# A change to a kernel

A Trainium2 kernel in Tile. Each change is traced through the code before it is run; then its result is given, and at the end why.

## The inputs

From the reference program:

~~~python
D_MODEL = 1024
BATCH = 1
SEQ = 256
DEPTH = 2
BRANCH_WIDTH = 512
N_BRANCHES = 3
SWA_Q_HEADS = 8
SWA_KV_HEADS = 2
SWA_GROUP = SWA_Q_HEADS // SWA_KV_HEADS
SWA_HEAD_DIM = BRANCH_WIDTH // SWA_Q_HEADS
WINDOW = 128
N_BUCKETS = 32
MAX_DISTANCE = 128
CONV_CHANNELS = BRANCH_WIDTH
CONV_WIDTH = 31
MLA_HEADS = 8
MLA_Q_RANK = 256
MLA_KV_RANK = 128
MLA_NOPE_DIM = 64
MLA_ROPE_DIM = 32
MLA_V_DIM = BRANCH_WIDTH // MLA_HEADS
ROPE_THETA = 10000.0
Q_BLOCK = 128
D_FF = 4 * D_MODEL
EPS = 1e-6
NEG_INF = -1e30
IN_SPLIT_SIZES = (
    SWA_Q_HEADS * SWA_HEAD_DIM,
    SWA_KV_HEADS * SWA_HEAD_DIM,
    SWA_KV_HEADS * SWA_HEAD_DIM,
    2 * CONV_CHANNELS,
    MLA_Q_RANK,
    MLA_KV_RANK,
    MLA_ROPE_DIM,
    N_BRANCHES * D_MODEL,
)
IN_COLS = sum(IN_SPLIT_SIZES)
IN_SPLIT_POINTS = tuple(sum(IN_SPLIT_SIZES[: i + 1]) for i in range(len(IN_SPLIT_SIZES) - 1))
GRID_W = 64
CTX_LEN = 256
RET_HEADS = 4
RET_DK = 128
RET_DV = 128
RET_CHUNK = 128
NA_HEADS = 8
def setup_inputs(seed=0):
    out = dict(first_inputs(seed))
    for name, value in second_inputs(seed + 1).items():
        if name != "x":
            out[name + "_2"] = value
    return out
def setup_inputs(seed=0):
    import zlib
    import numpy as np
    out = dict(_drawn_inputs(seed))
    spreads = {}
    factors = {'swa_sinks': 7.705,
     'g_q_norm': 8.0,
     'g_kv_norm': 4.817,
     'b_dw': 2.871,
     'b_conv_ln': 5.753,
     'ctx_2': 3.421,
     'b_mod_2': 5.042,
     'ab_log_decay_2': 28.64,
     'ab_rpb_2': 64.0,
     'pool_scale_2': 5.812,
     'moe_b_r1_2': 40.706,
     'moe_b_r2_2': 46.406}
    for name, (base, spread) in spreads.items():
        noise = np.random.default_rng([zlib.crc32(name.encode()), seed]).standard_normal(out[name].shape)
        drawn = base * np.exp(spread * noise) if base else spread * noise
        out[name] = jnp.asarray(drawn.astype(out[name].dtype))
    for name, factor in factors.items():
        out[name] = (out[name] * factor).astype(out[name].dtype)
    return out
~~~

## The kernel

This version passes the check below. Parts that the changes do not touch are left out, as marked.

~~~python
import math
from contextlib import ExitStack
import numpy as np
import concourse.bass as bass
import concourse.tile as tile
from concourse import mybir
F32 = mybir.dt.float32
F32R = mybir.dt.float32r
BF16 = mybir.dt.bfloat16
I32 = mybir.dt.int32
AF = mybir.ActivationFunctionType
ALU = mybir.AluOpType
AX = mybir.AxisListType
# ... lines 14 to 16 left out
D = 1024
# ... lines 18 to 36 left out
    k2 = np.arange(256)[None, :]
# ... lines 38 to 49 left out
    k2 = np.arange(256)[None, :]
# ... lines 51 to 54 left out
    off, parts, o = {}, [], 0
# ... lines 56 to 58 left out
        off[n] = (o, a.shape[1])
# ... lines 60 to 63 left out
    off, o = {}, 0
    for n, w in items:
        off[n] = (o, w)
# ... lines 67 to 80 left out
ALPHA = 4 ** 0.25
# ... lines 82 to 147 left out
    w1 = np.asarray(i["moe_w_r1_2"])
    w2 = np.asarray(i["moe_w_r2_2"]).transpose(0, 2, 1, 3).reshape(2, D, 32)
# ... lines 150 to 152 left out
    pw = np.asarray(i["pool_w_2"])[0]
# ... lines 154 to 173 left out
PA_W = [("gmix", 16), ("gmlp", 16), ("gfin", 8), ("sink", 16), ("gq", 4), ("gkv", 2), ("taps", 248),
# ... lines 175 to 214 left out
class K:
# ... lines 216 to 218 left out
    def dump(self, name, ap):
        if name in self.dbg:
            self.nc.sync.dma_start(self.dbg[name], ap)
    def pool(self, st, name, bufs=1, **kw):
        return st.enter_context(self.tc.tile_pool(name=name, bufs=bufs, reuse_waits="tile", **kw))
    def const(self, pool, items, name, key, eng=None):
        off, a = pack(items)
# ... lines 226 to 230 left out
        hi = self.whp.tile([128, 2048], F32R, name="wh")
        nc.scalar.copy(hi, raw)
        lo = self.wlp.tile([128, 2048], F32R, name="wl")
        nc.vector.tensor_sub(lo, raw, hi.bitcast(F32))
        return hi, lo
    def load_w(self, src, split=True):
# ... lines 237 to 239 left out
    def mm3(self, ps, wh, wl, xh, xl, start, stop):
        nc = self.nc
        nc.tensor.matmul(ps, wh, xh, start=start, stop=False, skip_group_check=True)
        nc.tensor.matmul(ps, wh, xl, start=False, stop=False, skip_group_check=True)
        nc.tensor.matmul(ps, wl, xh, start=False, stop=stop, skip_group_check=True)
    def mmt(self):
        return self.pmm.tile([128, 2, 256], F32, name="mm")
    def smt(self):
        return self.psm.tile([128, 512], F32, name="sm")
    def proj(self, srcs, x, blocks=4, width=512, kh=4, banks=None, k0=0, last=True):
        banks = banks or [self.mmt() for _ in range(blocks // 2)]
        for s, src in enumerate(srcs):
# ... lines 252 to 264 left out
        for s, src in enumerate(srcs):
# ... lines 266 to 277 left out
    def b2(r, n=2):
        return r[:, None, :].to_broadcast([128, n, 256])
    def split_to(self, src, scale=None, hi=None, lo=None):
        nc = self.nc
        if scale is None:
            nc.scalar.copy(hi, src)
            nc.vector.tensor_sub(lo, src, hi.bitcast(F32))
        else:
            nc.scalar.mul(hi, src, scale)
            nc.vector.scalar_tensor_tensor(lo, src, scale, hi.bitcast(F32), op0=ALU.mult, op1=ALU.subtract)
# ... lines 288 to 292 left out
        for _ in range(iters):
# ... lines 294 to 297 left out
    def s256(self, name, bufs=1):
        return self.sp.tile([128, 256], F32, name=name, bufs=bufs)
# ... lines 300 to 302 left out
        self.pmod = self.pool(self.ctx, "pmod", 1, space=PSUM)
        self.psm = self.pool(self.ctx, "psm", 3, space=PSUM)
        self.pmd = self.pool(self.ctx, "pmd", 1, space=PSUM)
        self.xT = self.cp.tile([128, 8, 256], F32, name="xT")
# ... lines 307 to 309 left out
        self.ident, self.ones = ck("ident"), ck("ones")
    def open_ab(self):
        st = self.sab = ExitStack()
# ... lines 313 to 315 left out
        self.hp = self.pool(st, "hp", 1)
        self.sp = self.pool(st, "sp", 1)
# ... lines 318 to 320 left out
        st = self.sa = ExitStack()
# ... lines 322 to 326 left out
    def a4(self, name, tag, bufs, shape=(128, 4, 256), dt=F32):
# ... lines 328 to 361 left out
        st = ExitStack()
# ... lines 363 to 404 left out
            oh = tp.tile([128, 4, 512], BF16, name="oh", bufs=2)
# ... lines 406 to 424 left out
        hi = self.hp.tile([128, 8, 256], F32R, name="xgh")
        lo = self.hp.tile([128, 8, 256], F32R, name="xgl")
# ... lines 427 to 434 left out
        ps = self.smt()
# ... lines 436 to 446 left out
    def layer_a(self, l):
# ... lines 448 to 456 left out
        C, P = self.C, self.P
# ... lines 458 to 462 left out
        nc.scalar.activation(ug, ug, AF.Tanh, scale=0.5)
# ... lines 464 to 470 left out
        ps = self.smt()
# ... lines 472 to 483 left out
        ps = self.proj([t["wcq"][l]], xg, blocks=2, width=256, kh=8)[0]
# ... lines 485 to 487 left out
        for b, ps in enumerate(banks):
# ... lines 489 to 532 left out
        for _ in mods:
            pass
        zh = self.hp.tile([128, 8, 256], F32R, name="xgh")
        zl = self.hp.tile([128, 8, 256], F32R, name="xgl")
# ... lines 537 to 549 left out
        live = set(range(len(gens)))
# ... lines 551 to 562 left out
        mx, nm, den, rd, es = sm8("mx"), sm8("nm"), sm8("den"), sm8("rd"), sm8("es")
# ... lines 564 to 601 left out
        yh, yl = self.ytile("yah"), self.ytile("yal")
# ... lines 603 to 606 left out
            yps = self.pmd.tile([128, 512], F32, name="md")
# ... lines 608 to 627 left out
        sq = self.ring("sqc", (128, 3, 256))
        nc.scalar.activation(sq, cc, AF.Square)
        ps = self.smt()
# ... lines 631 to 638 left out
        for hp in range(4):
# ... lines 640 to 658 left out
        for hp in range(4):
# ... lines 660 to 669 left out
        yh, yl = self.ytile("ych"), self.ytile("ycl")
# ... lines 671 to 673 left out
            yps = self.pmd.tile([128, 4, 128], F32, name="md")
# ... lines 675 to 690 left out
        acc = self.a4("cacc", "cacc", 1)
# ... lines 692 to 704 left out
        ps = self.smt()
        for c in range(4):
            nc.tensor.matmul(ps[:, 0:256], self.ones, acc[:, c, :], start=(c == 0), stop=(c == 3))
        mu = self.s256("mr")
        nc.vector.tensor_scalar(mu, ps[:, 0:256], 1.0 / 512, None, op0=ALU.mult)
        nc.vector.tensor_sub(acc, acc, self.b2(mu, 4))
        sq = self.ring("csq")
        nc.scalar.activation(sq, acc, AF.Square)
        ps = self.smt()
# ... lines 714 to 723 left out
        nc.scalar.activation(sq, acc, AF.Tanh, scale=0.5)
        nc.vector.scalar_tensor_tensor(acc, sq, 1.0, acc, op0=ALU.add, op1=ALU.mult)
        yh, yl = self.ytile("ybh"), self.ytile("ybl")
        self.split_to(acc, 0.5, hi=yh, lo=yl)
# ... lines 728 to 731 left out
        acc = [self.smt() for _ in range(3)] + [self.pmd.tile([128, 512], F32, name="md")]
# ... lines 733 to 754 left out
        ps = self.mmt()
# ... lines 756 to 777 left out
        nc.scalar.activation(sg, cv, AF.Tanh, scale=0.5)
        nc.vector.scalar_tensor_tensor(sg, sg, 1.0, cv, op0=ALU.add, op1=ALU.mult)
        sc = self.cp.tile([128, 8, 32], F32, name="sc32")
# ... lines 781 to 788 left out
            ps = self.pmod.tile([128, 512], F32, name="mod")
# ... lines 790 to 797 left out
            pt = self.pmod.tile([128, 512], F32, name="mod")
# ... lines 799 to 812 left out
        st = self.sbx = ExitStack()
# ... lines 814 to 866 left out
    def ctx_part(self):
# ... lines 868 to 873 left out
        src = lambda c: [t["wab"][c, h] for h in range(2)]
        kc, vc, kd = (self.n4(n, (128, 2, 512)) for n in ("kc", "vc", "kd"))
        for b, ps in enumerate(self.rows_proj(src(0), x)):
            nc.vector.tensor_copy(kc[:, b, :], ps)
        for b, ps in enumerate(self.rows_proj(src(1), x)):
            nc.vector.tensor_copy(vc[:, b, :], ps)
        wd = self.sp.tile([128, 2, 2, 4], F32, name="cdec")
# ... lines 881 to 887 left out
        for d in range(2):
# ... lines 889 to 891 left out
            for h in range(4):
                for b in range(2):
                    nc.tensor.matmul(ps[:, h * 128:(h + 1) * 128], kd[:, b, h * 128:(h + 1) * 128],
                                     vc[:, b, h * 128:(h + 1) * 128], start=(b == 0), stop=(b == 1),
                                     skip_group_check=True)
            nc.scalar.copy(self.St[:, d].rearrange("p h e -> p (h e)"), ps)
        self.nkc = self.pb.tile([128, 4, 256], F32, name="nkc")
        for b, ps in enumerate(self.proj(src(2), x)):
            nc.vector.tensor_copy(self.nkc[:, 2 * b:2 * b + 2, :], ps)
        self.nvc = self.pb.tile([128, 2, 512], F32, name="nvc")
        for b, ps in enumerate(self.rows_proj(src(3), x)):
            nc.vector.tensor_copy(self.nvc[:, b, :], ps)
    def rope_x(self, banks, dst, tab):
        nc = self.nc
        c, s = self.CB(tab + "c"), self.CB(tab + "s")
        for b, ps in enumerate(banks):
            o = dst[:, 2 * b:2 * b + 2, :]
            tmp = self.mp()
# ... lines 910 to 913 left out
    def mixer(self):
        nc, t = self.nc, self.t
        m = self.mc[0]
        hi = self.hp.tile([128, 8, 256], F32R, name="xgh")
        lo = self.hp.tile([128, 8, 256], F32R, name="xgl")
        x = lambda part, k: (hi, lo)[part][:, k, :]
        self.modulated(lambda k: self.xT[:, k, :], m[:, 0:8], m[:, 8:16], lambda k: x(0, k), lambda k: x(1, k))
        nc.vector.tensor_scalar(self.xT, self.xT, ALPHA, None, op0=ALU.mult)
        src = lambda c: [t["wab"][c, h] for h in range(2)]
        nqT = self.n4("nqT")
        for b, ps in enumerate(self.proj(src(6), x)):
            nc.vector.tensor_copy(nqT[:, 2 * b:2 * b + 2, :], ps)
        nkT = self.n4("nkT")
        for b, ps in enumerate(self.proj(src(2), x)):
            nc.vector.tensor_copy(nkT[:, 2 * b:2 * b + 2, :], ps)
        nv = self.n4("nv", (128, 2, 512))
        for b, ps in enumerate(self.rows_proj(src(3), x)):
# ... lines 931 to 934 left out
        def g_ret():
            rq, rk = self.n4("rq"), self.n4("rk")
            rv, rg = self.n4("rv", (128, 2, 512)), self.n4("rg", (128, 2, 512))
            self.rope_x(self.proj(src(4), x), rq, "q")
            yield
            self.rope_x(self.proj(src(0), x), rk, "k")
            yield
            for b, ps in enumerate(self.rows_proj(src(1), x)):
                nc.vector.tensor_copy(rv[:, b, :], ps)
            yield
            for b, ps in enumerate(self.rows_proj(src(5), x)):
                tg = self.mp((128, 512))
                nc.scalar.activation(tg, ps, AF.Tanh, scale=0.5)
                nc.vector.scalar_tensor_tensor(rg[:, b, :], tg, 1.0, ps, op0=ALU.add, op1=ALU.mult)
            yield
            out["ret"] = yield from self.retention(rq, rk, rv, rg)
        self.weave([(g_na(), 18), (g_ret(), 12), (iter(()), 1)])
        for c in range(2):
            banks = None
            for s, key in ((1, "na"), (0, "ret")):
                y = out[key]
                banks = self.proj([t["wabo"][c, s]], lambda part, k: y[part][:, k, :], banks=banks, k0=4 * (1 - s),
                                  last=(s == 0))
            for b in range(4):
# ... lines 959 to 987 stand in the diff
        yh, yl = yt("nah"), yt("nal")
        s8 = lambda n: self.sp.tile([128, 8], F32, name=n, bufs=2)
        for blk in range(2):
            yps = self.pmd.tile([128, 4, 128], F32, name="md")
            den, mx, nm, rd = s8("den"), s8("mx"), s8("nm"), s8("rd")
            for h in range(8):
                pr = slice((h % 2) * 64, (h % 2) * 64 + 64)
                hc = slice(h, h + 1)
                q = nqT[pr, h // 2, blk * 128:(blk + 1) * 128]
                ps = self.smt()
                nc.tensor.matmul(ps[:, 0:256], q, nkT[pr, h // 2, :], start=True, stop=True)
                nc.tensor.matmul(ps[:, 256:512], q, self.nkc[pr, h // 2, :], start=True, stop=True)
                P = self.ptp.tile([128, 512], F32, name="nP", tag="PT")
# ... lines 1001 to 1003 left out
                nc.vector.tensor_reduce(mx[:, hc], P, axis=AX.X, op=ALU.max)
                nc.vector.tensor_scalar(nm[:, hc], mx[:, hc], -1.0, None, op0=ALU.mult)
                nc.scalar.activation(P, P, AF.Exp, bias=nm[:, hc], accum_out=den[:, hc])
                nc.vector.reciprocal(rd[:, hc], den[:, hc])
                nc.vector.tensor_scalar(P, P, rd[:, hc], None, op0=ALU.mult)
                pt = self.smt()
                for kt in range(4):
                    nc.tensor.transpose(pt[:, kt * 128:(kt + 1) * 128], P[:, kt * 128:(kt + 1) * 128], self.ident)
                sb = self.pb.tile([128, 4, 128], F32, name="nPT", bufs=2)
                nc.scalar.copy(sb.rearrange("p a b -> p (a b)"), pt)
                for kt in range(4):
                    v = nv[:, kt, h * 64:(h + 1) * 64] if kt < 2 else self.nvc[:, kt - 2, h * 64:(h + 1) * 64]
                    nc.tensor.matmul(yps[pr, h // 2, :], v, sb[:, kt, :], start=(kt == 0), stop=(kt == 3),
                                     skip_group_check=True)
                yield
            sl = slice(blk * 128, (blk + 1) * 128)
            self.split_to(yps, hi=yh[:, :, sl], lo=yl[:, :, sl])
        return yh, yl
    def retention(self, rq, rk, rv, rg):
        nc, CB = self.nc, self.CB
        o, sq = self.n4("oret", (128, 2, 512)), self.n4("gsq", (128, 2, 512))
        ops = [self.mmt().rearrange("p a b -> p (a b)") for _ in range(2)]
        for h in range(4):
# ... lines 1027 to 1031 left out
            for d in range(2):
                nc.scalar.activation(qd[:, d, :], CB("qpos")[:, d * 256:(d + 1) * 256], AF.Exp,
                                     scale=self.lg[:, d * 4 + h:d * 4 + h + 1])
            nc.vector.tensor_mul(qd, qd, self.b2(rq[:, h, :]))
            for b in range(2):
                tk = slice(b * 128, (b + 1) * 128)
                out = ops[b][:, h * 128:(h + 1) * 128]
                for j in range(2):
                    nc.tensor.matmul(out, att[:, j, tk], rv[:, j, h * 128:(h + 1) * 128], start=(j == 0), stop=False,
                                     skip_group_check=True)
                for d in range(2):
                    nc.tensor.matmul(out, qd[:, d, tk], self.St[:, d, h, :], start=False, stop=(d == 1),
                                     skip_group_check=True)
            yield
        mu, va, r = (self.sp.tile([128, 8], F32, name=n) for n in ("gmu", "gva", "gr"))
        for b in range(2):
            nc.scalar.copy(o[:, b, :], ops[b])
        o8 = o.rearrange("p b (h e) -> p (b h) e", h=4)
        nc.vector.tensor_reduce(mu, o8, axis=AX.X, op=ALU.add)
        nc.vector.tensor_scalar(mu, mu, 1.0 / 128, None, op0=ALU.mult)
        nc.vector.tensor_sub(o8, o8, mu[:, :, None].to_broadcast([128, 8, 128]))
        nc.scalar.activation(sq, o, AF.Square)
        nc.vector.tensor_reduce(va, sq.rearrange("p b (h e) -> p (b h) e", h=4), axis=AX.X, op=ALU.add)
# ... lines 1055 to 1057 left out
        nc.vector.tensor_mul(o8, o8, r[:, :, None].to_broadcast([128, 8, 128]))
        nc.vector.scalar_tensor_tensor(o, o, 0.5, rg, op0=ALU.mult, op1=ALU.mult)
        yh, yl = self.n4("rth", dt=F32R), self.n4("rtl", dt=F32R)
        for b in range(2):
            ps = self.smt().rearrange("p (a b) -> p a b", a=4)
            for h in range(4):
                nc.tensor.transpose(ps[:, h, :], o[:, b, h * 128:(h + 1) * 128], self.ident)
            sl = slice(b * 128, (b + 1) * 128)
            self.split_to(ps, hi=yh[:, :, sl], lo=yl[:, :, sl])
        return yh, yl
    def pool_prep(self):
        nc, t = self.nc, self.t
        self.plh = self.trp.tile([128, 4, 512], F32R, name="plwh", tag="trl")
        self.pll = []
        for g in range(4):
            raw = self.hdp.tile([128, 512], F32, name="plw", tag="hT")
            nc.gpsimd.dma_start(raw, t["poolw"][:, g * 512:(g + 1) * 512])
# ... lines 1075 to 1100 stand in the diff
            for s in range(g):
                w = 2 ** s
                n = self.hdp.tile([128, 2, 272], F32, name="pls", tag="th")
                nc.vector.tensor_add(n[:, :, lo + w:hi - w], b[:, :, lo:hi - 2 * w], b[:, :, lo + 2 * w:hi])
# ... lines 1105 to 1132 stand in the diff
        for b in range(2):
# ... lines 1134 to 1237 stand in the diff
                    k = k2 * 2 + kk
# ... lines 1239 to 1265 stand in the diff
                        nc.tensor.matmul(ps[e * 64:(e + 1) * 64, :], x[:, k, c0:c0 + 64],
                                         wts[l, p][j][e][k // 4][:, (k % 4) * 512:(k % 4 + 1) * 512], start=(k == 0),
                                         stop=(k == 7), skip_group_check=True)
                outs.append(ps)
            g, u = outs
            th = self.hdp.tile([128, 512], F32, name="th")
            hd = self.hdp.tile([128, 512], F32, name="hd")
            nc.scalar.activation(th, g, AF.Tanh, scale=0.5)
            V.scalar_tensor_tensor(th, th, 1.0, g, op0=ALU.add, op1=ALU.mult)
            V.scalar_tensor_tensor(hd.rearrange("p (k a) -> p a k", k=4), th.rearrange("p (a k) -> p a k", k=4), 0.5,
# ... lines 1276 to 1288 stand in the diff
                        nc.tensor.matmul(ps[e * 64:(e + 1) * 64, :], hT[:, k, e * 64:(e + 1) * 64],
                                         wts[l, p][2][e][k // 2][:, o:o + 512], start=(k == 0), stop=(k == 3),
# ... lines 1291 to 1297 stand in the diff
                    o = acc[dd // 2][:, dd % 2, :]
                    nc.tensor.matmul(o, yh[:, cs], sct[p], start=(p == 0 and dd % 2 == 0), stop=False, skip_group_check=True)
# ... lines 1300 to 1312 stand in the diff
                                   op0=ALU.mult, op1=ALU.add)
    def loads(self, l, p):
        t = self.t
        def load(src, k):
            w = []
            v = src.rearrange("(p k) c -> p k c", k=k)
            for h in range(2):
                wt = self.mwp.tile([128, 2048], F32, name="mw")
                self.nc.sync.dma_start(wt.rearrange("p (k c) -> p k c", k=k // 2), v[:, h * k // 2:(h + 1) * k // 2, :])
                w.append(wt)
            return w
        self.wts[l, p] = [[load(t[n][l, 2 * p + e], k) for e in range(2)] for n, k in (("wg", 8), ("wu", 8), ("wdn2", 4))]
    def open_mw(self):
        st = self.smw = ExitStack()
        self.mwp = self.pool(st, "mwp", 12, side="right")
        self.wts = {}
    def open_c(self):
        st = self.sc = ExitStack()
        pc = self.pool(st, "pc")
        self.CC = self.const(pc, consts_c(), "cc", "cC", self.nc.gpsimd)
        self.wr = pc.tile([128, 2, 8, 36], F32, name="wr")
# ... lines 1334 to 1388 stand in the diff
        po, pw = offsets(PA_W)
        pa = self.cp.tile([128, pw], F32, name="ppa")
        nc.scalar.dma_start(pa, t["pA"])
        bo, bw = offsets(PB_W)
        pb = self.cp.tile([128, bw], F32, name="ppb")
        nc.gpsimd.dma_start(pb, t["pB"])
        self.P = lambda n: pa[:, po[n][0]:po[n][0] + po[n][1]]
        self.PB = lambda n: pb[:, bo[n][0]:bo[n][0] + bo[n][1]]
        self.mc = [self.cp.tile([128, 48], F32, name="mc0"), self.cp.tile([128, 48], F32, name="mc1")]
        self.mctx = self.cp.tile([128, 16], F32, name="mctx")
    def run(self, out):
        nc = self.nc
        self.params()
        self.setup()
        self.open_ab()
        for l in range(2):
            self.layer_a(l)
# ... lines 1406 to 1411 stand in the diff
                                           op0=ALU.mult, op1=ALU.mult)
        self.dump("xf", self.xT)
        self.ctx_part()
        self.mixer()
# ... lines 1416 to 1436 stand in the diff
def build(tc, t, out):
    with ExitStack() as ctx:
        k = K(tc, ctx, t)
        k.run(out)
# ... lines 1441 to 1454 left out
~~~

## The check

Each version is built for the chip and then run in the instruction-level simulator with its race detector on. The run must end, and the outputs must be finite and agree with the reference within bounds. A version can fail by a data race, a semaphore race, a deadlock, NaN or inf, wrong values, a read of memory that it has not written, or a refusal by the build. The simulator fills memory that was never written with NaN and refuses most reads of bytes that still belong to an earlier tile. Tile gives a tile its slot at its first write; tiles of one tag take their slots in the order in which the code first writes them, while other ready work may be reordered; a deadlock over slots is found when the kernel is built.

## Change 1, to the kernel above

~~~diff
--- before.py
+++ after.py
@@ -959,29 +959,60 @@
                 kk = c * 4 + b
                 nc.vector.scalar_tensor_tensor(self.xT[:, kk, :], banks[b // 2][:, b % 2, :], m[:, 16 + kk:17 + kk],
                                                self.xT[:, kk, :], op0=ALU.mult, op1=ALU.add)
-    def post_norm(self, i, j):
+    def affines(self):
+        nc = self.nc
+        g, b = self.PB("lng"), self.PB("lnb")
+        self.aff = {}
+        for i, j, m, o in ((0, 0, 0, 24), (0, 1, 1, 0), (1, 0, 1, 24)):
+            c = (i * 2 + j) * 8
+            gs, bs = g[:, c:c + 8], b[:, c:c + 8]
+            sh, sc = self.mc[m][:, o:o + 8], self.mc[m][:, o + 8:o + 16]
+            t = self.cp.tile([128, 4, 8], F32, name=f"aff{i}{j}")
+            nc.vector.tensor_scalar(t[:, 0, :], gs, ALPHA, None, op0=ALU.mult)
+            nc.vector.tensor_scalar(t[:, 1, :], bs, ALPHA, None, op0=ALU.mult)
+            nc.vector.tensor_mul(t[:, 2, :], gs, sc)
+            nc.vector.tensor_mul(t[:, 3, :], bs, sc)
+            nc.vector.tensor_add(t[:, 3, :], t[:, 3, :], sh)
+            self.aff[i, j] = t
+    def post_norm(self, i, j, mod=None, out=None):
         nc, ha = self.nc, self.xT
         ps = self.smt()
         for k in range(8):
             nc.tensor.matmul(ps[:, 0:256], self.ones, ha[:, k, :], start=(k == 0), stop=(k == 7))
-        mu = self.s256("mr")
-        nc.vector.tensor_scalar(mu, ps[:, 0:256], 1.0 / D, None, op0=ALU.mult)
-        ps = self.smt()
+        ps2 = self.smt()
         for h in range(4):
             sl = slice(2 * h, 2 * h + 2)
-            nc.vector.tensor_sub(ha[:, sl, :], ha[:, sl, :], self.b2(mu))
+            nc.vector.scalar_tensor_tensor(ha[:, sl, :], self.b2(ps[:, 0:256]), -1.0 / D, ha[:, sl, :], op0=ALU.mult,
+                                           op1=ALU.add)
             sq = self.mp()
             nc.scalar.activation(sq, ha[:, sl, :], AF.Square)
             for k in range(2):
-                nc.tensor.matmul(ps[:, 0:256], self.ones, sq[:, k, :], start=(h + k == 0), stop=(h == 3 and k == 1))
+                nc.tensor.matmul(ps2[:, 0:256], self.ones, sq[:, k, :], start=(h + k == 0), stop=(h == 3 and k == 1))
         r, v = self.s256("mr"), self.s256("v")
-        nc.vector.tensor_scalar(v, ps[:, 0:256], 1.0 / D, 1e-5, op0=ALU.mult, op1=ALU.add)
+        nc.vector.tensor_scalar(v, ps2[:, 0:256], 1.0 / D, 1e-5, op0=ALU.mult, op1=ALU.add)
         self.rsqrt(r, v, 256)
-        g, b = self.PB("lng"), self.PB("lnb")
+        if mod is None:
+            g, b = self.PB("lng"), self.PB("lnb")
+            for k in range(8):
+                c = (i * 2 + j) * 8 + k
+                nc.vector.scalar_tensor_tensor(ha[:, k, :], ha[:, k, :], g[:, c:c + 1], r, op0=ALU.mult, op1=ALU.mult)
+                nc.scalar.activation(ha[:, k, :], ha[:, k, :], AF.Identity, bias=b[:, c:c + 1])
+                if k % 2:
+                    eng = nc.sync if k % 4 == 1 else nc.gpsimd
+                    eng.dma_start(out[:, k - 1:k + 1, :], ha[:, k - 1:k + 1, :])
+            return
+        a = self.aff[i, j]
+        for h in range(4):
+            sl = slice(2 * h, 2 * h + 2)
+            nc.vector.tensor_mul(ha[:, sl, :], ha[:, sl, :], self.b2(r))
+            for k in (2 * h, 2 * h + 1):
+                if k % 2:
+                    nc.scalar.activation(mod(k), ha[:, k, :], AF.Identity, bias=a[:, 3, k:k + 1], scale=a[:, 2, k:k + 1])
+                else:
+                    nc.vector.tensor_scalar(mod(k), ha[:, k, :], a[:, 2, k:k + 1], a[:, 3, k:k + 1], op0=ALU.mult,
+                                            op1=ALU.add)
         for k in range(8):
-            c = (i * 2 + j) * 8 + k
-            nc.vector.scalar_tensor_tensor(ha[:, k, :], ha[:, k, :], g[:, c:c + 1], r, op0=ALU.mult, op1=ALU.mult)
-            nc.scalar.activation(ha[:, k, :], ha[:, k, :], AF.Identity, bias=b[:, c:c + 1])
+            nc.scalar.activation(ha[:, k, :], ha[:, k, :], AF.Identity, bias=a[:, 1, k:k + 1], scale=a[:, 0, k:k + 1])
     def na(self, nqT, nkT, nv):
         nc = self.nc
         yt = lambda n: self.pb.tile([128, 4, 256], F32R, name=n, tag="nay", bufs=2)
@@ -1075,26 +1106,23 @@
             lo = self.yp.tile([128, 512], F32R, name="plwl", tag="yh" if g < 2 else "yl")
             self.split_to(raw, hi=self.plh[:, g, :], lo=lo)
             self.pll.append(lo)
-        self.prc = self.scp.tile([128, 4, 256], F32, name="prc", tag="prc", bufs=1)
-        nc.gpsimd.dma_start(self.prc.rearrange("p g t -> p (g t)"), t["cP"])
+        self.prc = self.xs()[:, 0:4, :]
+        nc.gpsimd.dma_start(self.prc, t["cP"].rearrange("p (g t) -> p g t", g=4))
         self.pls2 = self.sp.tile([128, 8], F32, name="pls2")
         nc.vector.tensor_mul(self.pls2, self.PB("psc"), self.mc[1][:, 16:24])
+        self.plp = []
+        for g in range(4):
+            hp = self.hdp.tile([128, 2, 272], F32, name="plp", bufs=4)
+            nc.gpsimd.memset(hp[:, :, 0:8], 0.0)
+            nc.gpsimd.memset(hp[:, :, 264:272], 0.0)
+            self.plp.append(hp)
     def pool_mixer(self):
         nc, ha = self.nc, self.xT
-        m = self.mc[1]
-        hp = self.dmp.tile([128, 8, 272], F32, name="plp", tag="Dm")
-        nc.gpsimd.memset(hp[:, :, 0:8], 0.0)
-        nc.gpsimd.memset(hp[:, :, 264:272], 0.0)
         zh = self.trp.tile([128, 8, 256], F32R, name="plzh", tag="trh")
         zl = self.xsp.tile([128, 8, 256], F32R, name="plzl", tag="xs")
-        wt = lambda g, k, b: (self.plh[:, g, k * 256 + b * 128:k * 256 + b * 128 + 128],
-                              self.pll[g][:, k * 256 + b * 128:k * 256 + b * 128 + 128])
         for g in range(4):
             gs = slice(2 * g, 2 * g + 2)
-            for k in (2 * g, 2 * g + 1):
-                nc.vector.tensor_scalar(hp[:, k, 8:264], ha[:, k, :], m[:, 8 + k:9 + k], m[:, k:k + 1], op0=ALU.mult,
-                                        op1=ALU.add)
-            a = hp[:, gs, :]
+            a = self.plp[g]
             b = self.hdp.tile([128, 2, 272], F32, name="pls", tag="th")
             nc.vector.tensor_add(b[:, :, 1:272], a[:, :, 0:271], a[:, :, 1:272])
             lo, hi = 1, 272
@@ -1105,28 +1133,25 @@
                 lo, hi, b = lo + w, hi - w, n
             z = self.hdp.tile([128, 2, 256], F32, name="plz", tag="hd")
             nc.vector.tensor_mul(z, b[:, :, 8:264], self.prc[:, g, None, :].to_broadcast([128, 2, 256]))
-            nc.vector.tensor_sub(z, z, hp[:, gs, 8:264])
+            nc.vector.tensor_sub(z, z, a[:, :, 8:264])
             self.split_to(z, hi=zh[:, gs, :], lo=zl[:, gs, :])
             ps = self.mmt()
             for b in range(2):
                 for k in range(2):
-                    wh, wl = wt(g, k, b)
-                    self.mm3(ps[:, b, :], wh, wl, zh[:, 2 * g + k, :], zl[:, 2 * g + k, :], start=(k == 0 and b == 0),
-                             stop=(k == 1))
-            nc.vector.tensor_scalar(ha[:, gs, :], ha[:, gs, :], ALPHA, None, op0=ALU.mult)
+                    cs = slice(k * 256 + b * 128, k * 256 + b * 128 + 128)
+                    self.mm3(ps[:, b, :], self.plh[:, g, cs], self.pll[g][:, cs], zh[:, 2 * g + k, :], zl[:, 2 * g + k, :],
+                             start=(k == 0 and b == 0), stop=(k == 1))
             for b in range(2):
                 kk = 2 * g + b
                 nc.vector.scalar_tensor_tensor(ha[:, kk, :], ps[:, b, :], self.pls2[:, kk:kk + 1], ha[:, kk, :],
                                                op0=ALU.mult, op1=ALU.add)
-    def moe(self, l):
+    def xs(self):
+        return self.xsp.tile([128, 8, 256], F32, name="xs")
+    def moe(self, l, tT):
         nc, t, CC, tc = self.nc, self.t, self.CC, self.tc
+        V = nc.vector
         m = self.mc[l]
-        xs = lambda: self.xsp.tile([128, 8, 256], F32, name="xs")
-        tT = xs()
-        for k in range(8):
-            nc.vector.tensor_scalar(tT[:, k, :], self.xT[:, k, :], m[:, 32 + k:33 + k], m[:, 24 + k:25 + k], op0=ALU.mult,
-                                    op1=ALU.add)
-        nc.vector.tensor_scalar(self.xT, self.xT, ALPHA, None, op0=ALU.mult)
+        flat = lambda ps: ps.rearrange("p a b -> p (a b)")
         lgt = self.sp.tile([128, 2, 36], F32, name="lgt")
         ps = self.mmt()
         wr = self.wr[:, l]
@@ -1134,104 +1159,90 @@
             for k in range(8):
                 nc.tensor.matmul(ps[:, b, 0:36], tT[:, k, b * 128:(b + 1) * 128], wr[:, k, :], start=(k == 0), stop=(k == 7))
         br = self.PB("br")[:, l * 36:(l + 1) * 36]
-        nc.vector.tensor_add(lgt, ps[:, :, 0:36], br[:, None, :].to_broadcast([128, 2, 36]))
+        V.tensor_add(lgt, ps[:, :, 0:36], br[:, None, :].to_broadcast([128, 2, 36]))
+        sm = lambda name, n: self.sp.tile([128, 2, n], F32, name=name)
+        bc = lambda a, n: a.to_broadcast([128, 2, n])
+        iota = CC("iota")[:, None, :]
+        def first_max(x, n, name):
+            mx, oh, ix, mi = sm(name + "m", 1), sm(name + "o", n), sm("ix", 32)[:, :, 0:n], sm("mi", 1)
+            V.tensor_reduce(mx, x, axis=AX.X, op=ALU.max)
+            V.tensor_tensor(oh, x, bc(mx, n), op=ALU.is_ge)
+            V.scalar_tensor_tensor(ix, oh, -64.0, bc(iota[:, :, 0:n], n), op0=ALU.mult, op1=ALU.add)
+            V.tensor_reduce(mi, ix, axis=AX.X, op=ALU.min)
+            V.tensor_tensor(oh, ix, bc(mi, n), op=ALU.is_equal)
+            return mx, oh
+        gm, og = first_max(lgt[:, :, 0:4], 4, "g")
+        off = sm("off", 4)
+        V.tensor_scalar(off, og, -1.0, 1.0e38, op0=ALU.add, op1=ALU.mult)
+        le = sm("le", 32)
+        for b in range(2):
+            V.tensor_tensor(le[:, b].rearrange("p (g e) -> p g e", g=4), lgt[:, b, 4:36].rearrange("p (g e) -> p g e", g=4),
+                            off[:, b, :, None].to_broadcast([128, 4, 8]), op=ALU.add)
+        v1, o1 = first_max(le, 32, "a")
+        V.scalar_tensor_tensor(le, o1, -3.0e38, le, op0=ALU.mult, op1=ALU.add)
+        v2, o2 = first_max(le, 32, "b")
+        A = sm("selA", 32)
+        V.tensor_add(A, o1, o2)
+        ps = flat(self.mmt())
+        nc.tensor.matmul(ps[:, 0:32], CC("tri"), A[:, 0], start=True, stop=True)
+        nc.tensor.matmul(ps[:, 32:64], CC("tri"), A[:, 1], start=True, stop=False)
+        nc.tensor.matmul(ps[:, 32:64], self.ones, A[:, 0], start=False, stop=True)
+        nc.tensor.matmul(ps[:, 64:96], self.ones, A[:, 0], start=True, stop=False)
+        nc.tensor.matmul(ps[:, 64:96], self.ones, A[:, 1], start=False, stop=True)
+        pos = sm("pos", 32)
+        V.tensor_scalar(pos, A, -1.0, 1000.0, op0=ALU.add, op1=ALU.mult)
+        V.tensor_add(pos, pos, ps[:, 0:64].rearrange("p (b e) -> p b e", b=2))
+        dms = [None] * 8
+        def dispatch(q):
+            d = self.dmp.tile([128, 2, 4, 64], F32R, name="Dm")
+            for b in range(2):
+                V.tensor_tensor(d[:, b], CC("iota")[:, None, 0:64].to_broadcast([128, 4, 64]),
+                                pos[:, b, 4 * q:4 * q + 4, None].to_broadcast([128, 4, 64]), op=ALU.is_equal)
+            dms[q] = d
+        dispatch(0)
         trh = self.trp.tile([128, 2, 1024], F32R, name="trh")
         trl = self.trp.tile([128, 2, 1024], F32R, name="trl")
         for b in range(2):
             for c in range(2):
-                ps = self.mmt().rearrange("p a b -> p (a b)")
+                pr = flat(self.mmt())
                 for k in range(4):
-                    nc.tensor.transpose(ps[:, k * 128:(k + 1) * 128], tT[:, c * 4 + k, b * 128:(b + 1) * 128], self.ident)
-                iv = ps.rearrange("p (a k) -> p k a", k=8)
+                    nc.tensor.transpose(pr[:, k * 128:(k + 1) * 128], tT[:, c * 4 + k, b * 128:(b + 1) * 128], self.ident)
+                iv = pr.rearrange("p (a k) -> p k a", k=8)
                 oh = trh[:, b].rearrange("p (k a) -> p k a", k=8)[:, :, c * 64:(c + 1) * 64]
                 ol = trl[:, b].rearrange("p (k a) -> p k a", k=8)[:, :, c * 64:(c + 1) * 64]
                 nc.scalar.copy(oh, iv)
-                nc.vector.tensor_sub(ol, iv, oh.bitcast(F32))
-        V = nc.vector
-        sm = lambda name, n: self.sp.tile([128, 2, n], F32, name=name)
-        bc = lambda a, n: a.to_broadcast([128, 2, n])
-        i8 = CC("iota")[:, None, 0:8]
-        lgg, lge = lgt[:, :, 0:4], lgt[:, :, 4:36]
-        def first_max(x, n, name):
-            mx, oh, ix, mi = sm(name + "m", 1), sm(name + "o", n), sm(name + "i", n), sm(name + "j", 1)
-            V.tensor_reduce(mx, x, axis=AX.X, op=ALU.max)
-            V.tensor_tensor(oh, x, bc(mx, n), op=ALU.is_ge)
-            V.scalar_tensor_tensor(ix, oh, -64.0, bc(i8[:, :, 0:n], n), op0=ALU.mult, op1=ALU.add)
-            V.tensor_reduce(mi, ix, axis=AX.X, op=ALU.min)
-            V.tensor_tensor(oh, ix, bc(mi, n), op=ALU.is_equal)
-            return mx, oh
-        gm, og = first_max(lgg, 4, "g")
-        ge = sm("ge", 4)
-        V.tensor_sub(ge, lgg, bc(gm, 4))
+                V.tensor_sub(ol, iv, oh.bitcast(F32))
+        ge, gs, w1, w2 = sm("ge", 4), sm("gs", 1), sm("w1", 1), sm("w2", 1)
+        V.tensor_sub(ge, lgt[:, :, 0:4], bc(gm, 4))
         nc.scalar.activation(ge, ge, AF.Exp)
-        gs = sm("gs", 1)
         V.tensor_reduce(gs, ge, axis=AX.X, op=ALU.add)
         V.reciprocal(gs, gs)
-        le, tmp = sm("le", 8), sm("let", 8)
-        V.tensor_mul(le, lge[:, :, 0:8], bc(og[:, :, 0:1], 8))
-        for g in range(1, 4):
-            V.tensor_mul(tmp, lge[:, :, g * 8:g * 8 + 8], bc(og[:, :, g:g + 1], 8))
-            V.tensor_add(le, le, tmp)
-        v1, o1 = first_max(le, 8, "a")
-        le2 = sm("le2", 8)
-        V.scalar_tensor_tensor(le2, o1, -3.0e38, le, op0=ALU.mult, op1=ALU.add)
-        v2, o2 = first_max(le2, 8, "b")
-        w2, w1 = sm("w2", 1), sm("w1", 1)
         V.tensor_sub(w2, v2, v1)
         nc.scalar.activation(w2, w2, AF.Exp)
         V.tensor_scalar(w1, w2, 1.0, None, op0=ALU.add)
         V.reciprocal(w1, w1)
         V.tensor_mul(w1, w1, gs)
         V.tensor_mul(w2, w2, w1)
-        sel8, wt8 = sm("sel8", 8), sm("wt8", 8)
-        V.tensor_add(sel8, o1, o2)
-        V.tensor_mul(wt8, o1, bc(w1, 8))
-        V.tensor_mul(tmp, o2, bc(w2, 8))
-        V.tensor_add(wt8, wt8, tmp)
-        A, comb = self.sp.tile([128, 2, 32], F32, name="selA"), self.sp.tile([128, 2, 32], F32, name="comb")
-        for b in range(2):
-            ob = og[:, b, :, None].to_broadcast([128, 4, 8])
-            V.tensor_mul(A[:, b].rearrange("p (g e) -> p g e", g=4), sel8[:, b, None, :].to_broadcast([128, 4, 8]), ob)
-            V.tensor_mul(comb[:, b].rearrange("p (g e) -> p g e", g=4), wt8[:, b, None, :].to_broadcast([128, 4, 8]), ob)
-        ps = self.mmt().rearrange("p a b -> p (a b)")
-        nc.tensor.matmul(ps[:, 0:32], CC("tri"), A[:, 0], start=True, stop=True)
-        nc.tensor.matmul(ps[:, 32:64], CC("tri"), A[:, 1], start=True, stop=False)
-        nc.tensor.matmul(ps[:, 32:64], self.ones, A[:, 0], start=False, stop=True)
-        nc.tensor.matmul(ps[:, 64:96], self.ones, A[:, 0], start=True, stop=False)
-        nc.tensor.matmul(ps[:, 64:96], self.ones, A[:, 1], start=False, stop=True)
-        pos = self.sp.tile([128, 2, 32], F32, name="pos")
-        V.tensor_scalar(pos, A, -1.0, 1000.0, op0=ALU.add, op1=ALU.mult)
-        V.tensor_add(pos, pos, ps[:, 0:64].rearrange("p (b e) -> p b e", b=2))
+        comb = sm("comb", 32)
+        V.tensor_mul(comb, o1, bc(w1, 32))
+        V.tensor_mul(o2, o2, bc(w2, 32))
+        V.tensor_add(comb, comb, o2)
+        ov = sm("ov", 32)
+        V.scalar_tensor_tensor(ov, pos, 63.5, comb, op0=ALU.is_ge, op1=ALU.mult)
         cnt = self.sp.tile([128, 1], F32, name="cnt")
         V.tensor_reduce(cnt, ps[:, 64:96], axis=AX.X, op=ALU.max)
         cnti = self.sp.tile([128, 1], I32, name="cnti")
         V.tensor_copy(cnti, cnt)
-        Dm = self.dmp.tile([128, 2, 32, 64], F32R, name="Dm")
-        for b in range(2):
-            V.tensor_tensor(Dm[:, b], CC("iota")[:, None, 0:64].to_broadcast([128, 32, 64]),
-                            pos[:, b, :, None].to_broadcast([128, 32, 64]), op=ALU.is_equal)
-        self.dump(f"comb{l}", comb)
-        ov = self.sp.tile([128, 2, 32], F32, name="ov")
-        V.scalar_tensor_tensor(ov, pos, 63.5, comb, op0=ALU.is_ge, op1=ALU.mult)
-        rv = nc.values_load(cnti[0:1, 0:1], min_val=0, max_val=256)
-        with tc.If(rv > 64):
-            self.overflow(l, ov, tT)
         acc = [self.smt() for _ in range(3)] + [self.pmd.tile([128, 512], F32, name="md")]
         acc = [a.rearrange("p (a b) -> p a b", a=2) for a in acc]
-        Df = Dm.bitcast(F32)
-        wsl = self.sp.tile([128, 16], F32, name="wsl")
-        pw = self.mmt().rearrange("p a b -> p (a b)")
-        for p in range(16):
-            for b in range(2):
-                nc.tensor.matmul(pw[:, 2 * p:2 * p + 2], Df[:, b, 2 * p:2 * p + 2, :].rearrange("p e s -> p (e s)"),
-                                 comb[:, b, 2 * p:2 * p + 2], start=(b == 0), stop=(b == 1))
-        pv = pw[:, 0:32].rearrange("p (a c) -> p a c", c=2)
-        V.tensor_copy(wsl[0:64, :], pv[0:64, :, 0])
-        V.tensor_copy(wsl[64:128, :], pv[64:128, :, 1])
         xsel = [None] * 8
         sct = [None] * 16
+        wsl = [None] * 16
         def gather(q):
-            x = xs()
+            if q:
+                dispatch(q)
+            x = self.xs()
+            d = dms[q].rearrange("p b e s -> p b (e s)")
             for k2 in range(4):
                 ps = self.pmod.tile([128, 2, 256], F32, name="mod")
                 for kk in range(2):
@@ -1239,27 +1250,37 @@
                     n = 0
                     for tr in (trh, trl):
                         for b in range(2):
-                            nc.tensor.matmul(ps[:, kk, :], tr[:, b, k * 128:(k + 1) * 128],
-                                             Dm[:, b, 4 * q:4 * q + 4, :].rearrange("p e s -> p (e s)"),
+                            nc.tensor.matmul(ps[:, kk, :], tr[:, b, k * 128:(k + 1) * 128], d[:, b],
                                              start=(kk == 0 and n == 0), stop=(n == 3), skip_group_check=True)
                             n += 1
-                nc.scalar.copy(x[:, 2 * k2:2 * k2 + 2, :], ps)
+                if k2 % 2:
+                    V.tensor_copy(x[:, 2 * k2:2 * k2 + 2, :], ps)
+                else:
+                    nc.scalar.copy(x[:, 2 * k2:2 * k2 + 2, :], ps)
             xsel[q] = x
+        def scatter(q):
+            d = dms[q].bitcast(F32).rearrange("p b e s -> p b (e s)")
             for pp in range(2):
                 p = 2 * q + pp
+                cs = slice(pp * 128, pp * 128 + 128)
                 ps = self.pmod.tile([128, 2, 256], F32, name="mod")
                 for b in range(2):
-                    nc.tensor.transpose(ps[:, 0, b * 128:(b + 1) * 128],
-                                        Df[:, b, 2 * p:2 * p + 2, :].rearrange("p e s -> p (e s)"), self.ident)
+                    nc.tensor.transpose(ps[:, 0, b * 128:(b + 1) * 128], d[:, b, cs], self.ident)
+                for b in range(2):
+                    nc.tensor.matmul(ps[:, 1, 0:2], d[:, b, cs], comb[:, b, 2 * p:2 * p + 2], start=(b == 0), stop=(b == 1),
+                                     skip_group_check=True)
                 s = self.scp.tile([128, 256], F32R, name="sct")
-                nc.vector.tensor_copy(s, ps[:, 0, :])
-                sct[p] = s
+                w = self.scp.tile([128, 1], F32, name="wsl")
+                V.tensor_copy(s, ps[:, 0, :])
+                V.tensor_copy(w[0:64], ps[0:64, 1, 0:1])
+                V.tensor_copy(w[64:128], ps[64:128, 1, 1:2])
+                sct[p], wsl[p] = s, w
         wts = self.wts
         def gateup(p):
             x = xsel[p // 2]
             outs = []
             for j in range(2):
-                ps = self.mmt().rearrange("p a b -> p (a b)")
+                ps = flat(self.mmt())
                 for k in range(8):
                     for e in range(2):
                         c0 = (p % 2) * 128 + e * 64
@@ -1276,13 +1297,13 @@
                                    u.rearrange("p (a k) -> p a k", k=4), op0=ALU.mult, op1=ALU.mult)
             return hd
         def down(p, hd):
-            ps = self.mmt().rearrange("p a b -> p (a b)")
+            ps = flat(self.mmt())
             for k in range(4):
                 nc.tensor.transpose(ps[:, k * 128:(k + 1) * 128], hd[:, k * 128:(k + 1) * 128], self.ident)
             hT = self.hdp.tile([128, 4, 128], F32, name="hT")
             nc.scalar.copy(hT.rearrange("p a b -> p (a b)"), ps)
             for half in range(2):
-                ps = self.mmt().rearrange("p a b -> p (a b)")
+                ps = flat(self.mmt())
                 for k in range(4):
                     for e in range(2):
                         o = (k % 2) * 1024 + half * 512
@@ -1291,7 +1312,7 @@
                                          skip_group_check=True)
                 yh = self.yp.tile([128, 512], F32R, name="yh")
                 yl = self.yp.tile([128, 512], F32R, name="yl")
-                self.split_to(ps, wsl[:, p:p + 1], hi=yh, lo=yl)
+                self.split_to(ps, wsl[p], hi=yh, lo=yl)
                 for d in range(4):
                     dd = half * 4 + d
                     cs = slice(d * 128, (d + 1) * 128)
@@ -1300,13 +1321,20 @@
                     nc.tensor.matmul(o, yl[:, cs], sct[p], start=False, stop=(p == 15), skip_group_check=True)
         gather(0)
         prev = gateup(0)
+        scatter(0)
         for p in range(1, 16):
             if p % 2 == 0:
                 gather(p // 2)
             self.loads(l, p)
             cur = gateup(p)
             down(p - 1, prev)
+            if p % 2 == 0:
+                scatter(p // 2)
             prev = cur
+            if p == 5:
+                rv = nc.values_load(cnti[0:1, 0:1], min_val=0, max_val=256)
+                with tc.If(rv > 64):
+                    self.overflow(l, ov, trh, trl)
         down(15, prev)
         for k in range(8):
             V.scalar_tensor_tensor(self.xT[:, k, :], acc[k // 2][:, k % 2, :], m[:, 40 + k:41 + k], self.xT[:, k, :],
@@ -1334,55 +1362,65 @@
         self.nc.gpsimd.dma_start(self.wr.rearrange("p l k c -> p (l k c)"), self.t["wr"])
         self.xsp = self.pool(st, "xsp", 2)
         self.trp = self.pool(st, "trp", 1)
-        self.dmp = self.pool(st, "dmp", 1)
-        self.scp = self.pool(st, "scp", 3)
+        self.dmp = self.pool(st, "dmp", 2)
+        self.scp = self.pool(st, "scp", 4)
         self.hdp = self.pool(st, "hdp", 2)
         self.yp = self.pool(st, "yp", 2)
         self.sp = self.pool(st, "sp3", 1)
         self.ptp = self.pool(st, "ptp3", 2)
-    def overflow(self, l, ov, tT):
+    def overflow(self, l, ov, trh, trl):
         nc, t, tc = self.nc, self.t, self.tc
         V = nc.vector
         m = self.mc[l]
-        ps = self.mmt().rearrange("p a b -> p (a b)")
+        flat = lambda ps: ps.rearrange("p a b -> p (a b)")
+        ps = flat(self.mmt())
         for b in range(2):
             nc.tensor.transpose(ps[0:32, b * 128:(b + 1) * 128], ov[:, b, :], self.ident)
         ovT = self.yp.tile([32, 256], F32, name="ovT", tag="yh")
         V.tensor_copy(ovT, ps[0:32, 0:256])
         nc.sync.dma_start(t["scr_ov"], ovT)
+        tT = self.xs()
+        for k in range(8):
+            ps = self.mmt()
+            for b in range(2):
+                o = ps[:, 0, b * 128:(b + 1) * 128]
+                cs = slice(k * 128, (k + 1) * 128)
+                nc.tensor.matmul(o, trh[:, b, cs].bitcast(F32), self.ident, start=True, stop=False)
+                nc.tensor.matmul(o, trl[:, b, cs].bitcast(F32), self.ident, start=False, stop=True)
+            V.tensor_copy(tT[:, k, :], ps[:, 0, :])
         with tc.For_i(0, 32, 1) as i:
             row = self.yp.tile([128, 256], F32, name="ovr", tag="yh")
             nc.sync.dma_start(row, t["scr_ov"][bass.ds(i, 1), :].broadcast_to([128, 256]))
-            acc = [self.smt() for _ in range(3)] + [self.pmd.tile([128, 512], F32, name="md")]
-            acc = [a.rearrange("p (a b) -> p a b", a=2) for a in acc]
+            hid = [self.hdp.tile([128, 2, 256], F32, name="ohd", tag="hd") for _ in range(2)]
             for c in range(4):
-                cs = slice(c * 128, (c + 1) * 128)
                 pg = self.mmt()
                 for j, src in enumerate((t["wg"], t["wu"])):
-                    w = self.hdp.tile([128, 4, 128], F32, name="ow", tag="th")
+                    v = src[l, bass.ds(i, 1), :, c * 128:(c + 1) * 128].rearrange("o (p k) c -> p (o k) c", k=8)
                     for kh in range(2):
-                        if kh:
-                            w = self.hdp.tile([128, 4, 128], F32, name="ow", tag="th")
-                        nc.sync.dma_start(w, src[l, bass.ds(i, 1), kh * 512:(kh + 1) * 512, cs].rearrange(
-                            "o (k p) c -> p (o k) c", p=128))
+                        w = self.hdp.tile([128, 4, 128], F32, name="ow", tag="hT")
+                        nc.sync.dma_start(w, v[:, kh * 4:kh * 4 + 4, :])
                         for k in range(4):
                             nc.tensor.matmul(pg[:, j, :], w[:, k, :], tT[:, kh * 4 + k, :], start=(j + kh + k == 0),
                                              stop=(kh == 1 and k == 3), skip_group_check=True)
-                th = self.hdp.tile([128, 256], F32, name="oth", tag="hd")
+                h = hid[c // 2][:, c % 2, :]
+                th = self.hdp.tile([128, 256], F32, name="oth", tag="th")
                 nc.scalar.activation(th, pg[:, 0, :], AF.Tanh, scale=0.5)
                 V.scalar_tensor_tensor(th, th, 1.0, pg[:, 0, :], op0=ALU.add, op1=ALU.mult)
                 V.scalar_tensor_tensor(th, th, 0.5, pg[:, 1, :], op0=ALU.mult, op1=ALU.mult)
-                V.tensor_mul(th, th, row)
-                for d in range(2):
-                    wd = self.hdp.tile([128, 512], F32, name="owd", tag="hT")
-                    nc.sync.dma_start(wd, t["wdn2"][l, bass.ds(i, 1), cs, d * 512:(d + 1) * 512].rearrange("o p c -> (o p) c"))
-                    for k in range(4):
-                        dd = d * 4 + k
-                        nc.tensor.matmul(acc[dd // 2][:, dd % 2, :], wd[:, k * 128:(k + 1) * 128], th,
-                                         start=(c == 0 and dd % 2 == 0), stop=(c == 3), skip_group_check=True)
-            for k in range(8):
-                V.scalar_tensor_tensor(self.xT[:, k, :], acc[k // 2][:, k % 2, :], m[:, 40 + k:41 + k], self.xT[:, k, :],
-                                       op0=ALU.mult, op1=ALU.add)
+                V.tensor_mul(h, th, row)
+            for d in range(4):
+                ps = self.mmt()
+                for c in range(4):
+                    wd = self.hdp.tile([128, 256], F32, name="owd", tag="hT")
+                    nc.sync.dma_start(wd, t["wdn2"][l, bass.ds(i, 1), c * 128:(c + 1) * 128, d * 256:(d + 1) * 256].rearrange(
+                        "o p c -> (o p) c"))
+                    for k in range(2):
+                        nc.tensor.matmul(ps[:, k, :], wd[:, k * 128:(k + 1) * 128], hid[c // 2][:, c % 2, :],
+                                         start=(c == 0 and k == 0), stop=(c == 3), skip_group_check=True)
+                for k in range(2):
+                    dd = d * 2 + k
+                    V.scalar_tensor_tensor(self.xT[:, dd, :], ps[:, k, :], m[:, 40 + dd:41 + dd], self.xT[:, dd, :],
+                                           op0=ALU.mult, op1=ALU.add)
     def params(self):
         nc, t = self.nc, self.t
         self.cp = self.pool(self.ctx, "const")
@@ -1406,6 +1444,7 @@
         self.sa.close()
         self.open_b()
         self.decay_tables()
+        self.affines()
         r = self.rms_stat(self.s256("mr"), self.mp)
         for k in range(8):
             nc.vector.scalar_tensor_tensor(self.xT[:, k, :], self.xT[:, k, :], self.P("gfin")[:, k:k + 1], r,
@@ -1416,21 +1455,19 @@
         self.sbx.close()
         self.open_mw()
         self.loads(0, 0)
-        self.post_norm(0, 0)
-        self.dump("xmix", self.xT)
         self.sab.close()
         self.open_c()
-        self.moe(0)
+        tT = self.xs()
+        self.post_norm(0, 0, lambda k: tT[:, k, :])
+        self.moe(0, tT)
         self.loads(1, 0)
         self.pool_prep()
-        self.post_norm(0, 1)
-        self.dump("h0", self.xT)
+        self.post_norm(0, 1, lambda k: self.plp[k // 2][:, k % 2, 8:264])
         self.pool_mixer()
-        self.post_norm(1, 0)
-        self.dump("hp", self.xT)
-        self.moe(1)
-        self.post_norm(1, 1)
-        nc.sync.dma_start(out, self.xT)
+        tT2 = self.xs()
+        self.post_norm(1, 0, lambda k: tT2[:, k, :])
+        self.moe(1, tT2)
+        self.post_norm(1, 1, out=out)
         self.sc.close()
         self.smw.close()
 _SCRATCH = [("scr_bk", (49152,), BF16), ("scr_bias", (8, 49152), F32), ("scr_ov", (32, 256), F32)]
~~~

### Trace

1. The diff, in order.
- `affines`: three `[128, 4, 8]` tiles in `cp`, combining `lng`, `lnb`, `mc`.
- `post_norm`: a second `smt` bank, mean taken straight from PSUM, three output forms (DMA to `out`, `mod(k)`, ALPHA-scaled `xT`).
- `pool_prep`/`pool_mixer`: `prc` moves to tag `xs`; four `plp` tiles; padding memsets move.
- `moe`: 32-wide routing, per-quarter `Dm` (bufs 2), `wsl` in `scp` (bufs 4), `scatter` split from `gather`, and the overflow `If` moved to the end of trip p == 5.
- `overflow`: takes `trh, trl`, rebuilds `tT` in tag `xs`, accumulates in `mmt`, adds `hid`, two tiles of tag `hd`.
- `run`: `open_c` precedes the first `post_norm`; `tT` tiles are passed in.

2. `affines`. With xhat the normalised value, `mod` should be (xhat·g + b)·sc + sh. `t[:, 2]` = g·sc and `t[:, 3]` = b·sc + sh; rows 0 and 1 are ALPHA·g and ALPHA·b. Offsets are (0, 24) for moe 0, (1, 0) for the pool, (1, 24) for moe 1, the same `m[:, 24+k]`, `m[:, 32+k]`, `m[:, k]`, `m[:, 8+k]` that the removed lines used. The algebra agrees. The complete writers of `mc` are left out; the call stands after both layers and `open_b`.

3. `post_norm`. `scalar_tensor_tensor(ha, b2(ps), -1/D, ha)` gives ha − mean. Is it legal to have PSUM and SBUF together? The Trainium skill's PSUM page allows one PSUM tensor input to a VectorE instruction; only `ps` is one. `ps` and `ps2` are two of the three `sm` slots. `mod(k)` is written before the last loop overwrites `ha[:, k]`, so it reads xhat as intended. In the final form each DMA of `k - 1:k + 1` follows both activations of its pair.

4. Pool. The `plp` tiles have their own tag with 4 buffers; columns 0..7 and 264..271 are memset, and 8..263 are written by `mod` through `self.plp[k // 2][:, k % 2, 8:264]`, with k = 0..7 filling all four tiles. No hole is left. Tag `xs` has two slots: `prc`, `plzl`, then `tT2`, which is first written in `post_norm(1, 0)` after `pool_mixer` has finished with `prc`. That ordering closes.

5. Routing. `off` is 0 for the chosen group and −1e38 elsewhere, so `le` holds logits or about −1e38. After the first choice, `-3.0e38` is added to one finite logit, giving about −3e38, inside fp32 range. The first-max by iota works on 32 columns since `oh * -64 + iota` ranks chosen entries below the rest. `A` is formed before `o2` is overwritten by `V.tensor_mul(o2, o2, bc(w2, 32))`. The `mi` and `ix` scratch tiles are reused in sequence by one helper. Values look equivalent.

6. `scatter`. Does the `start=True` matmul into `ps[:, 1, 0:2]` destroy the transposes in `ps[:, 0]` of the same bank? The PSUM page states `first_mm` clears bits, not data, so the transposed values stay. `w` is filled by its two halves, partitions 0..63 and 64..127. `scatter(0)` precedes `down(0)` at p = 1; `scatter(1)` at p = 2 follows `down(1)` and precedes `down(2)` at p = 3. With 4 `sct` and 4 `wsl` buffers nothing is starved.

7. `Dm`: `gather(q)` calls `dispatch(q)`, later `scatter(q)` reads it. At p = 2 `dms[0]` was last read by `scatter(0)`, so two slots are ample.

8. Now the `If` at p == 5. Which tiles are live across it? At p = 5: `cur = gateup(5)`, `down(4, prev)`, `prev = cur`, then the `If`. `xsel[2]` was last read by `gateup(5)`, so `tT = self.xs()` inside finds a slot. The `sm` and `md` accumulators stay open, and the new body uses only `mmt` for PSUM. `trh` and `trl` are still held and readable. For tag `yh`, `down(4)` has consumed its tiles, and `ovT` plus `row` need two slots of two. All of these fit.

9. Tag `hd`. `gateup` writes `hd = self.hdp.tile([128, 512], F32, name="hd")`, and `self.hdp = self.pool(st, "hdp", 2)` gives that tag two slots. Running it: `hd(0)` at slot 0, `hd(1)` at slot 1, ..., `hd(4)` at slot 0, `hd(5)` at slot 1. `down(4)` frees slot 0. `hd(5)` is `prev`, and its readers are the transposes in `down(5, prev)`, which is called at p = 6, after the `If` in the code.

10. The overflow body: `hid = [self.hdp.tile([128, 2, 256], F32, name="ohd", tag="hd") for _ in range(2)]`. The first write of `hid[0]` is at c = 0 through `h = hid[c // 2][:, c % 2, :]`; it gets slot 0. At c = 2 `hid[1]` has its first write. Can `hid[0]` be released by then? No: the down loop reads `hid[c // 2]` for c = 0..3, after all four c trips. So slot 0 is occupied and the only other slot holds `hd(5)`. `hid[1]` needs the release of `hd(5)`.

11. Could `down(5)`'s transposes be scheduled before the `If`, freeing slot 1? They write `ps = flat(self.mmt())`, a tile of tag `mm`. Tiles of a tag are first written in code order, and the overflow's `mm` tiles (the `ov` transposes, the `tT` rebuild, `pg`, the down loop's `ps`) all stand earlier, with `gateup(6)`'s tiles also between. The `If` is scheduled as one discrete unit whose contents cannot interleave with outside instructions. So `down(5)` waits on the unit, and the unit waits on `down(5)`. The cycle does not depend on whether `rv > 64` holds at run time, because the body is scheduled whether taken or not.

12. Does the old body's use of the tag matter? It used `oth`, tag `hd`, one tile at a time, and stood before `gather(0)`, when no `hd` of `gateup` was live. The block moved inside the pipelined loop, and two simultaneous tiles were put on the tag. Tags `th` and `hT` at this point are free: `th(5)` was last read in `gateup(5)` and `hT` of `down(4)` is consumed.

13. Weighing. The routing, normalisation and pool rewrites hold where printed. The slot cycle on `hd` is certain on every schedule and is met at build, before the simulator could meet any other fault. The forecast is a deadlock over slots: `hid[1]` waits for `hd(5)`, which is released only by `down(5)` after the `If`. The remaining doubt is unseen space limits, which would be a different refusal.

Verdict before the run: it deadlocks (chance of passing: 4 in 100).

### Result

The version deadlocked.

~~~text
DeadlockException: Deadlock detected!
Tile Dm_13096 (needed by I-13097, InstTensorTensor from kernel.py::1199) is waiting for a slot of tag 'Dm' (without tag= or offset=, a tile's tag is its name) of pool 'dmp' (bufs=2); all of that tag's slots are held by Dm_12520, Dm_12808.
Tile mod_12534 (needed by I-12535, InstMatmult from kernel.py::1253) is waiting for a slot of tag 'mod' (without tag= or offset=, a tile's tag is its name) of pool 'pmod' (bufs=1); all of that tag's slots are held by mod_12524.
Tile ohd_12322 (needed by I-12252, BassTileConditionalBlock from kernel.py::1336) is waiting for a slot of tag 'hd' of pool 'hdp' (bufs=2); only 1 of that tag's slots is held (by hd_12185), but this control-flow block can't start until as many are free as its body uses.
Tile mw_12580 (needed by I-12581, InstDMACopy from kernel.py::1349) is waiting for a slot of tag 'mw' (without tag= or offset=, a tile's tag is its name) of pool 'mwp' (bufs=12); all of that tag's slots are held by mw_12142, mw_12144, mw_12146, mw_12148, mw_12564, mw_12566, mw_12568, mw_12570, mw_12572, mw_12574, mw_12576, mw_12578.
If the tiles on a line above must be live at the same time, raise bufs= for their tag or give some of them another tag.
  line 1488, in kernel: with tile.TileContext(nc) as tc:
~~~

## Trying a fix

Steps 9 to 11 found this: `ohd_12322`, tag `hd`, bufs=2, faces `hd_12185`, the `hd(5)` that `down(5)` reads after the conditional block at line 1336. The `Dm`, `mod` and `mw` lines queue behind it. The idle `plp` tag can hold both `hid` tiles.

~~~diff
--- before.py
+++ after.py
@@ -1392,5 +1392,5 @@
             row = self.yp.tile([128, 256], F32, name="ovr", tag="yh")
             nc.sync.dma_start(row, t["scr_ov"][bass.ds(i, 1), :].broadcast_to([128, 256]))
-            hid = [self.hdp.tile([128, 2, 256], F32, name="ohd", tag="hd") for _ in range(2)]
+            hid = [self.hdp.tile([128, 2, 256], F32, name="ohd", tag="plp", bufs=4) for _ in range(2)]
             for c in range(4):
                 pg = self.mmt()
~~~

Tag `plp` has four slots of 2176 bytes per partition, enough for two 2048-byte tiles without more space. In `moe(0)` the padding memsets come later in code; in `moe(1)` `pool_mixer` has finished reading. The block then leaves `hd(5)` alone, and its `yh`, `xs`, `th`, `hT` tiles fit as printed. The remaining risk is a wrong value that the deadlock hid, so passing is likely but not sure. Chance of passing: 74 in 100.

The patched version passed the check.

The run bears out the cause, and `[128, 2, 272]` in F32 gives the forecast's 2176 bytes per slot; the patched version was not run on a chip. The patch cures the fault for the check. It keeps the change whole, but `pool_prep`'s `plp` memsets can no longer run ahead of the first `moe`'s block. Another place, not run: the `If` after `down(15, prev)`, where no `hd` tile is live.

## Why change 1 failed

The deciding rule comes from the message: the block "can't start until as many are free as its body uses". Both `hid` tiles are live together, since the down loop reads them after the c loop. In the old kernel the `If` stood before `gather(0)`, when no `gateup` result was live.

On a chip. The build stops while the instructions are being ordered, so no program exists and nothing reaches a chip.

The trace in hindsight. Steps 9 to 11 decided it. One of their claims is false: step 10 says of `hid[0]` that "it gets slot 0". By the message the whole block waits for two free `hd` slots before it starts, so `hid[0]` gets none. Step 1 also errs in calling `Dm` "per-quarter": `dms` has eight entries, each for four of the 32 experts. The slot sequence 0, 1, 0, 1, 0, 1 for `hd(0)` to `hd(5)` recounts correctly. The space doubt of step 13 is settled by the pass of the patched version, which opens the same pools. Step 2 rested partly on left-out writers of `mc`; the pass of the patched version supports it.

To carry over. When a control-flow block is placed or moved, or its body takes more tiles of a tag, count for each pool tag the slots its body uses plus those of tiles live across the new position that its body does not use, and compare the sum with `bufs`, since the block needs all its slots before it starts.
